# A change to a kernel

A Trainium2 kernel in raw Bass. Each change is traced through the code before it is run; then its result is given, and at the end why.

## The inputs

From the reference program:

~~~python
D_MODEL = 1024
BATCH = 1
SEQ = 256
DEPTH = 1
DEC_BATCH = 8
DEC_SEQ = 8
PAST_LEN = 2048
PAGE_SIZE = 128
D_CONF = D_MODEL
CONF_KERNEL = 31
D_SSM = D_MODEL
SSM_HEAD_DIM = 64
SSM_HEADS = D_SSM // SSM_HEAD_DIM
SSM_GROUPS = 2
SSM_HPG = SSM_HEADS // SSM_GROUPS
SSM_STATE = 128
SSM_CONV = 4
SSD_CHUNK = 128
XBC_DIM = D_SSM + 2 * SSM_GROUPS * SSM_STATE
D_MIX = D_CONF + D_SSM
IN_COLS = 2 * D_CONF + D_SSM + XBC_DIM + SSM_HEADS
MOE_GROUPS = 4
EXPERTS_PER_GROUP = 8
N_EXPERTS = MOE_GROUPS * EXPERTS_PER_GROUP
TOP_K_INNER = 2
D_EXPERT = D_MODEL // 2
EPS = 1e-6
kernel_name = 'hymba_conformer_ssd_hmoe_step'
~~~

The reference program's inputs, by name, type and shape:

~~~text
x_prompt: float32 [1, 256, 1024]
x_sample: float32 [8, 8, 1024]
state_conf_conv: float32 [1, 8, 30, 1024]
state_ssm_conv: float32 [1, 8, 3, 1536]
state_ssm: float32 [1, 8, 16, 64, 128]
ln_mix: float32 [1, 1024]
w_in: float32 [1, 1024, 4624]
conf_dw_w: float32 [1, 31, 1024]
conf_dw_b: float32 [1, 1024]
conf_ln_g: float32 [1, 1024]
conf_ln_b: float32 [1, 1024]
ssm_conv_w: float32 [1, 4, 1536]
ssm_conv_b: float32 [1, 1536]
ssm_dt_bias: float32 [1, 16]
ssm_a_log: float32 [1, 16]
ssm_d: float32 [1, 16]
ssm_norm_g: float32 [1, 1024]
w_out: float32 [1, 2048, 1024]
ln_ffn: float32 [1, 1024]
router_group_w: float32 [1, 1024, 4]
router_group_b: float32 [1, 4]
router_expert_w: float32 [1, 4, 1024, 8]
router_expert_b: float32 [1, 4, 8]
expert_w_gate: float32 [1, 32, 1024, 512]
expert_w_up: float32 [1, 32, 1024, 512]
expert_w_down: float32 [1, 32, 512, 1024]
ln_final: float32 [1024]
~~~

## The kernel

This version passes the check below. Parts that the changes do not touch are left out, as marked.

~~~python
from contextlib import ExitStack
import concourse.bass as bass
from concourse import mybir
ALU = mybir.AluOpType
ACT = mybir.ActivationFunctionType
AX = mybir.AxisListType
F32 = mybir.dt.float32
I32 = mybir.dt.int32
P = 128
D = 1024
KD = D // P
TP = 256
NB, TB = 8, 8
TS = NB * TB
T = TP + TS
TILES = [(0, 128), (128, 128), (256, 64)]
NC = D // P
KW = 31
HIST = KW - 1
SW = 4
SH = SW - 1
H, HD, NS, G = 16, 64, 128, 2
XBC = D + 2 * G * NS
XC_N = XBC // P
C_UA, C_UB, C_Z, C_X, C_DT = 0, D, 2 * D, 3 * D, 3 * D + XBC
SEQ_W = HIST + TB
U_W = HIST + TP + NB * SEQ_W
XSEQ_W = SH + TB
X_W = SH + TP + NB * XSEQ_W
EPS = 1e-6
NE, EG, NG = 32, 8, 4
FE = 512
CAP = 64
MAXPASS = T // CAP
NC_POOL = 6
BIG = 8192.0
R = 6
UNIT = 4096
UNITS = ["ub0", "ua0", "ub1", "ua1", "x0", "x1", "x2", "z0", "z1", "o0", "o1", "o2", "o3"]
N_MIX = len(UNITS)
R_DWB, R_LNG, R_LNB, R_NG, N_PAR = KW, KW + 1, KW + 2, KW + 3, KW + 4
def bank_jobs():
    jobs = [(("xt", r, q), "dve") for r in range(3) for q in range(2)]
# ... lines 44 to 61 left out
    for r in range(3):
# ... lines 63 to 65 left out
        if r == 0:
            jobs += [(("var",), "act")]
        if r > 0:
            jobs += [(("eb", r, q), "act") for q in range(2 if r < 2 else 1)]
        if r == 1:
            jobs += [(("hpT", q), "act") for q in range(2)]
        if r == 1:
            jobs += [(("yo", q), "dve") for q in range(2)]
        if r < 2:
            jobs += [((kind, r, q), "act" if r == 0 else "dve") for kind in ("yd", "st") for q in range(2)]
    jobs += [(("yds",), "dve")]
    for c in range(NC):
        jobs += [(("h0T", c, q), "act") for q in range(2)]
        jobs += [(("sts", c, q), "dve") for q in range(2)]
        jobs += [(("yos", c), "dve")]
    jobs += [(("rms",), "act")]
    jobs += [(("rms1",), "act")]
    jobs += [(("out", r, q), "dve") for r in range(2) for q in range(2)] + [(("outs",), "dve")]
    jobs += [(("h2", r, q), "dve") for r in range(3) for q in range(2)]
    jobs += [(("lg",), "dve"), (("rank",), "dve"), (("slots",), "dve")]
    return jobs
JOBS = bank_jobs()
J = {name: n for n, (name, _) in enumerate(JOBS)}
RANK = {}
# ... lines 90 to 92 left out
def build(nc, A, O):
    hn_dram = nc.dram_tensor("hn_scratch", (T, D), F32).ap()
    ye_dram = nc.dram_tensor("ye_scratch", (T * 4, D // 2), F32).ap()
    with ExitStack() as ctx:
        def sb(name, shape, dt=F32):
            return ctx.enter_context(nc.sbuf_tensor(name, shape, dt))
        sems = {}
        def S(name):
            if name not in sems:
                sems[name] = ctx.enter_context(nc.semaphore("s_" + name))
            return sems[name]
        bank = [ctx.enter_context(nc.psum_tensor(f"bank{i}", [P, 512], F32)) for i in range(8)]
        ring = sb("ring", [P, R, UNIT])
        xt = sb("xt", [P, 3, D])
# ... lines 107 to 110 left out
        vv = sb("vv", [P, NC, T])
        xc = sb("xc", [P, XC_N, T])
        yt = sb("yt", [P, NC, T])
        flat = lambda t: t[:, :, :].rearrange("p c t -> p (c t)")
        zf, vf, xcf, yf = flat(zz), flat(vv), flat(xc), flat(yt)
        ident = sb("ident", [P, P])
        tri = sb("tri", [P, P])
        later = sb("later", [P, P])
        before = sb("before", [P, P])
# ... lines 120 to 131 left out
        ssq = sb("ssq", [P, 8])
        rst = sb("rst", [P, 8])
# ... lines 134 to 161 left out
        ebs = ra[:, 2048:2560].rearrange("p (c i) -> p c i", c=NC)
# ... lines 163 to 172 left out
        hn = xcf[:, 0:3 * D].rearrange("p (r d) -> p r d", r=3)
# ... lines 174 to 180 left out
        rbias = zf[:, 2336:2372]
        gfin = vf[:, 0:D]
        at = [4096]
        def moe(n):
            at[0] += n
            assert at[0] <= NC * U_W + KD * T
            return ra[:, at[0] - n:at[0]]
        r3 = lambda t: t.rearrange("p (r n) -> p r n", r=3)
        lg = r3(moe(3 * 36))
        e1, e2, aa, pos = (r3(moe(3 * NE)) for _ in range(4))
        og, sg4, t4 = (r3(moe(3 * NG)) for _ in range(3))
        le, o1, o2, s8, t8 = (r3(moe(3 * EG)) for _ in range(5))
# ... lines 193 to 205 left out
        M_SSUM, M_G1, M_M1, M_M2, M_E, M_R, M_W1, M_W2, M_S1, M_S2, M_T = range(11)
        def toks(r):
            return slice(TILES[r][0], TILES[r][0] + TILES[r][1])
        def bc(ap, shape):
            return ap.to_broadcast(shape)
        def wait(eng, sem, value):
            if isinstance(value, int) and value <= 0:
                return
            eng.wait_ge(sem, value)
        def wait_apart(eng, sem, value):
            eng.wait_ge(S("ident"), 1)
            eng.wait_ge(sem, value)
        filled = S("filled")
        free = {"act": S("act_read"), "dve": S("dve_read")}
        def take(pe, *name):
            n = J[name]
            if n >= 8:
                pe.wait_ge(free[JOBS[n - 8][1]], RANK[n - 8] + 1)
            return bank[n % 8]
        def got(eng, *name):
            eng.wait_ge(filled, J[name] + 1)
            return bank[J[name] % 8]
        def read_of(name):
            n = J[name]
            return free[JOBS[n][1]], RANK[n] + 1
        def after_read(eng, *name):
            eng.wait_ge(*read_of(name))
        ring_in = [S(f"ring_in{s}") for s in range(R)]
        def landed(eng, unit):
            n = UNITS.index(unit)
            eng.wait_ge(ring_in[n % R], 16 * (n // R + 1))
            return ring[:, n % R, :]
# ... lines 238 to 243 left out
        def expert_src(m, e):
            w = [A["expert_w_gate"], A["expert_w_up"], A["expert_w_down"]][m % 3]
            v = w[0, bass.ds(e, 1)].rearrange("e a b -> (e a) b")
            return v.rearrange("(p k) f -> p (k f)", p=P)
        @block.sync
        def _(sp_):
            def load_x(r, sem):
                t0, n = TILES[r]
                src = A["x_prompt"][0, t0:t0 + n, :] if r < 2 else A["x_sample"].rearrange("b t d -> (b t) d")
                sp_.dma_start(xt[0:n, r, :], src).then_inc(sem, 16)
            for r in range(3):
                load_x(r, S(f"x_in{r}"))
            sp_.dma_start(lnmix[:, :], A["ln_mix"].rearrange("a (p k) -> (a p) k", k=KD)).then_inc(S("mix_in"), 16)
            last = {"ub0": ("in", "a", 3), "ua0": ("in", "a", 3), "ub1": ("in", "a", 7), "ua1": ("in", "a", 7),
                    "x0": ("in", "x", 3), "x1": ("in", "x", 7), "x2": ("in", "x", 11),
                    "z0": ("in", "z", 3), "z1": ("in", "z", 7)}
            col = {"ub": C_UB, "ua": C_UA, "x": C_X, "z": C_Z}
            def slot_free(n):
                if n >= R:
                    old = UNITS[n - R]
                    if old == "o3":
                        sp_.wait_ge(filled, J[("outs",)] + 1)
                    elif old[0] == "o":
                        sp_.wait_ge(S("wo_used"), int(old[1]) + 1)
                    else:
                        sp_.wait_ge(filled, J[last[old]] + 1)
            for n, unit in enumerate(UNITS):
                slot_free(n)
# ... lines 272 to 274 left out
                else:
                    c0 = col[kind] + 512 * i
                    dst, src = ring[:, n % R, :].rearrange("p (k c) -> p k c", k=KD), w_in[:, :, c0:c0 + 512]
                sp_.dma_start(dst, src).then_inc(ring_in[n % R], 16)
                if n == 1:
                    ld = lambda dst, src: sp_.dma_start(dst, src).then_inc(S("par_in"), 16)
                    ld(pst[0:KW, :], A["conf_dw_w"][0])
                    for row, name in ((R_DWB, "conf_dw_b"), (R_LNG, "conf_ln_g"), (R_LNB, "conf_ln_b"),
# ... lines 283 to 289 left out
            def first_expert_unit(m):
                slot_free(N_MIX + m)
                sp_.dma_start(ring[:, u_slot[m], :], expert_src(m, m // 3)).then_inc(ring_in[u_slot[m]], 16)
            pair = lambda t, c: t[0, :, 2 * c:2 * c + 2].rearrange("b h p n -> (h p) b n")
            for c in range(NC):
# ... lines 295 to 313 left out
            with sp_.Fori(1, NE // 2) as i:
                for m in range(R):
                    b = m // 3
                    sp_.wait_ge(S("gu_done") if m % 3 < 2 else S("dn_done"), 2 * i + b - 1)
                    sp_.dma_start(ring[:, u_slot[m], :], expert_src(m, 2 * i + b)).then_inc(ring_in[u_slot[m]], 16)
            sp_.wait_ge(S("count_ready"), 1)
            over = sp_.value_load(mcount[0:1, 0:1], min_val=0, max_val=T)
            with sp_.If(over > CAP):
                sp_.wait_ge(S("dn_done"), NE)
                with sp_.Fori(0, MAXPASS - 1) as q:
                    with sp_.Fori(0, NE) as e:
                        sp_.wait_ge(S("sl_next"), q * NE + e + 1)
                        for m in range(3):
                            sp_.dma_start(ring[:, m, :], expert_src(m, e)).then_inc(S("sl_w"), 16)
            sp_.wait_ge(S("ye_all"), 1)
            sp_.wait_ge(S("dn_done"), NE)
            ye_tok = ye_dram.rearrange("(t c) n -> t (c n)", c=4)
            for r, (t0, n) in enumerate(TILES):
                sp_.dma_start(ring[0:n, r, 0:2 * D], ye_tok[t0:t0 + n, :]).then_inc(S("ye_in"), 16)
            for r, (t0, n) in enumerate(TILES):
                sp_.wait_ge(S("y_final"), r + 1)
                dst = O["y_prompt"][0, t0:t0 + n, :] if r < 2 else O["y_sample"].rearrange("b t d -> (b t) d")
                sp_.dma_start(dst, xt[0:n, r, :]).then_inc(S("y_out"), 16)
            sp_.wait_ge(S("y_out"), 48)
            sp_.wait_ge(S("hp_out"), 16)
        @block.gpsimd
        def _(pool):
            own = [0]
            def link(ins):
                own[0] += 1
                ins.then_inc(S("pool_own"), 1)
                pool.wait_ge(S("pool_own"), own[0])
            pool.memset(rst[:, :], 1.0)
            link(pool.memset(ssq[:, :], 0.0))
            pool.memset(ssq[:, 7:8], EPS).then_inc(S("eps"), 1)
            for m in (ident, before, later):
                pool.memset(m[:, :], 0.0)
# ... lines 351 to 354 left out
            sel = lambda o, pat, op, fill, base, cm: pool.affine_select(
                out=o, in_=o, compare_op=op, fill=fill, base=base, pattern=pat, channel_multiplier=cm)
            sel(ident[:, :], [[-1, P]], ALU.not_equal, 1.0, 0, 1).then_inc(S("ident"), 1)
            sel(tri[:, :], [[1, P]], ALU.is_ge, 0.0, 0, -1)
            sel(later[:, :], [[1, P]], ALU.is_ge, 1.0, 0, -1)
# ... lines 360 to 410 left out
            for r, (t0, n) in enumerate(TILES):
# ... lines 412 to 416 left out
                pool.tensor_tensor(xw[0:n, :].rearrange("p (h c) -> p h c", h=H),
                                   xdt[0:n, r, :].rearrange("p (h c) -> p h c", h=H),
                                   bc(dte[0:n, :].unsqueeze(2), [n, H, HD]), ALU.mult).then_inc(S("xw"), 1)
                after_read(pool, "cb", r)
                pool.wait_ge(S("segexp"), 4 * r + 4)
# ... lines 422 to 426 left out
            for g in range(NG):
                pool.dma_start(wr[:, :, NG + EG * g:NG + EG * g + EG],
                               A["router_expert_w"][0, g].rearrange("(p k) n -> p k n", k=KD))\
                    .then_inc(S("wr_in"), 16)
            pool.dma_start(rbias[:, 0:NG], A["router_group_b"].to_broadcast([P, NG])).then_inc(S("wr_in"), 16)
            pool.dma_start(rbias[:, NG:], A["router_expert_b"].rearrange("a g e -> a (g e)").to_broadcast([P, NE]))\
                .then_inc(S("wr_in"), 16)
# ... lines 434 to 447 left out
            def carry_wait(w):
                pool.tensor_tensor(wait_word[:, w:w + 1], halfrow, halfrow, ALU.add)
            def gather_dma(b):
                pool.indirect_dma_start(gat[b], None, hn_dram[:, :],
                                        bass.IndirectOffsetOnAxis(ap=gcur[b][0:CAP, 0:1], axis=0),
                                        bounds_check=T - 1, oob_is_err=False).then_inc(S(f"gath{b}"), 16)
            def scatter_dma(b, sem):
                pool.indirect_dma_start(ye_dram[:, :], bass.IndirectOffsetOnAxis(ap=scur[b][:, 0:1], axis=0),
                                        yo[b], None, bounds_check=4 * T - 1, oob_is_err=False)\
                    .then_inc(sem, 16)
# ... lines 458 to 460 left out
            def expert(i, b):
                e = 2 * i + b
                wait(pool, S("xg_T"), e)
                pool.tensor_copy(gcur[1 - b], gidx[:, bass.ds(e + 1, 1)])
                wait(pool, S(f"scat{b}"), 16 * i)
                pool.tensor_copy(scur[b], sidx[:, bass.ds(e, 1)]).then_inc(S("cur"), 1)
                pool.wait_ge(S("cur"), e + 2)
                carry_wait(0)
                gather_dma(1 - b)
                pool.wait_ge(S("yo"), e + 1)
                carry_wait(1)
                scatter_dma(b, S(f"scat{b}"))
# ... lines 473 to 503 left out
        def _(pe):
            pe.wait_ge(S("ident"), 1)
            for r, (t0, n) in enumerate(TILES):
                pe.wait_ge(S("xn"), r + 1)
                for q in range(2):
# ... lines 509 to 511 left out
                    ins.then_inc(filled, 1)
            pe.wait_ge(*read_of(("xt", 2, 1)))
            def project(name, unit, c):
                pt = take(pe, *name)
                if unit is None:
                    w, m = wdt, H
                else:
                    w, m = landed(pe, unit).rearrange("p (k c) -> p k c", k=KD)[:, :, P * c:P * c + P], P
                for k in range(KD):
                    ins = pe.matmul(pt[0:m, 0:T], w[:, k, :], ht[:, k, :], start=k == 0, stop=k == KD - 1)
                ins.then_inc(filled, 1)
# ... lines 523 to 671 left out
            pt = take(pe, "yds")
            for k in range(NC):
                for hh in range(2):
                    hd = 2 * k + hh
                    ins = pe.matmul(pt[64 * hh:64 * hh + 64, TS * k:TS * k + TS],
                                    xdt[0:TS, 2, HD * hd:HD * hd + HD], segs[:, hd, :], start=True, stop=True)
            ins.then_inc(filled, 1)
            pe.wait_ge(S("xw"), 3)
            pe.wait_ge(S("bm"), 1)
            for c in range(NC):
                g = c // 4
                pe.wait_ge(S(f"h0_in{c}"), 16)
                for q in range(2):
                    pt = take(pe, "h0T", c, q)
                    for k in range(4):
                        ins = pe.transpose(pt[:, P * k:P * k + P], h0[c][:, 4 * q + k, :], ident[:, :])
                    ins.then_inc(filled, 1)
                for q in range(2):
                    pt = take(pe, "sts", c, q)
                    pe.matmul(pt[:, :].rearrange("p (b n) -> p b n", b=4),
                              xw[32 * q:32 * q + 32, P * c:P * c + P],
                              bm[32 * q:32 * q + 32, :, NS * g:NS * g + NS], start=True, stop=True)\
                        .then_inc(filled, 1)
                after_read(pe, "h0T", c, 1)
                pt = take(pe, "yos", c)
                for b in range(NB):
                    ins = pe.matmul(pt[:, TB * b:TB * b + TB], h0t[c % 2][:, b, :],
                                    xc[:, NC + G + g, TP + TB * b:TP + TB * b + TB], start=True, stop=True)
                ins.then_inc(filled, 1)
            pe.wait_ge(S("ysq"), 1)
            for g, name in enumerate(("rms", "rms1")):
                pt = take(pe, name)
                for k in range(4):
                    ins = pe.matmul(pt[:, 0:T], ones[:, :], sq[:, 4 * g + k, :], start=k == 0, stop=k == 3)
                ins.then_inc(filled, 1)
            ob = [take(pe, "out", r, q) for r in range(2) for q in range(2)] + [take(pe, "outs")]
            for c in range(2 * NC):
                w = landed(pe, f"o{c // 4}").rearrange("p (c n) -> p c n", c=4)[:, c % 4, :]
                if c == 0:
                    pe.wait_ge(S("v_done"), 1)
                if c == NC:
                    pe.wait_ge(S("y_done"), 1)
                mix = vv[:, c, :] if c < NC else yt[:, c - NC, :]
                last = c == 2 * NC - 1
                for r in range(2):
                    for q in range(2):
                        ins = pe.matmul(ob[2 * r + q][:, :], mix[:, toks(r)], w[:, 512 * q:512 * q + 512],
                                        start=c == 0, stop=last)
                        if last:
                            ins.then_inc(filled, 1)
                for q in range(2):
                    ins = pe.matmul(ob[4][64 * q:64 * q + 64, :], mix[:, toks(2)], w[:, 512 * q:512 * q + 512],
                                    start=c == 0, stop=last)
                if last:
                    ins.then_inc(filled, 1)
                elif c % 4 == 3:
                    ins.then_inc(S("wo_used"), 1)
            for r, (t0, n) in enumerate(TILES):
                pe.wait_ge(S("hn"), r + 1)
                for q in range(2):
                    pt = take(pe, "h2", r, q)
                    for k in range(4):
                        ins = pe.transpose(pt[:, P * k:P * k + n], hn[0:n, r, 4 * q + k:D:KD], ident[0:n, 0:n])
                    ins.then_inc(filled, 1)
            pe.wait_ge(S("wr_in"), 16 * 7)
            after_read(pe, "h2", 2, 1)
            pt = take(pe, "lg")
            for r, (t0, n) in enumerate(TILES):
                for k in range(KD):
                    ins = pe.matmul(pt[0:n, 36 * r:36 * r + 36], h2t[:, k, t0:t0 + n], wr[:, k, :],
                                    start=k == 0, stop=k == KD - 1)
            ins.then_inc(filled, 1)
            pe.wait_ge(S("chosen"), 1)
# ... lines 745 to 751 left out
            def slot_values(pt):
                for n_, (r, w) in enumerate([(r, w) for r in range(3) for w in range(2)]):
                    n = TILES[r][1]
                    ins = pe.matmul(pt[:, 0:3 * NE], osel[0:n, r, w, :],
                                    val[w][0:n, r, :, :].rearrange("p c e -> p (c e)"), start=n_ == 0, stop=n_ == 5)
                return ins
# ... lines 758 to 761 left out
            def tokens_T(b):
                for k in range(KD):
                    ins = pe.transpose(bank[2 + b][:, CAP * k:CAP * k + CAP], gat[b][:, k:D:KD], ident[0:CAP, 0:CAP])
                return ins
            def carry_wait(b):
                pe.transpose(bank[2 + b][:, 0:P], ident[:, :], ident[:, :])
            def gate_up(b, wg, wu):
                for k in range(KD):
                    st = dict(start=k == 0, stop=k == KD - 1)
                    pe.matmul(bank[b][0:CAP, :], xgt[b][:, k, :], wg[:, FE * k:FE * k + FE], **st)
                    ins = pe.matmul(bank[b][CAP:P, :], xgt[b][:, k, :], wu[:, FE * k:FE * k + FE], **st)
                return ins
            def hidden_T(b):
                for k in range(4):
                    ins = pe.transpose(bank[4 + b][:, CAP * k:CAP * k + CAP], hid[b][:, k:FE:4], ident[0:CAP, 0:CAP])
                return ins
            def down(b, wd):
                for k in range(4):
                    for q in range(2):
                        ins = pe.matmul(bank[6 + b][CAP * q:CAP * q + CAP, :], hidt[b][:, k, :],
                                        wd[:, D * k + 512 * q:D * k + 512 * q + 512], start=k == 0, stop=k == 3)
                return ins
            pe.wait_ge(S("gath0"), 16)
            tokens_T(0).then_inc(S("xg_T"), 1)
            def expert(i, b):
# ... lines 787 to 791 left out
                wait(pe, S("hid"), e - 1)
                gate_up(b, ring[:, m[0], :], ring[:, m[1], :]).then_inc(S("gu_done"), 1)
                pe.wait_ge(S(f"gath{1 - b}"), 16 * (i + 1 + b))
                wait(pe, S("xgt"), e)
# ... lines 796 to 802 left out
                wait(pe, S("yo"), e - 1)
                down(b, ring[:, m[2], :]).then_inc(S("dn_done"), 1)
            for b in range(2):
                expert(0, b)
# ... lines 807 to 810 left out
            with pe.If(over > CAP):
                pe.wait_ge(S("xgt"), NE + 1)
                pe.wait_ge(S("yo"), NE)
                with pe.Fori(0, MAXPASS - 1) as q:
# ... lines 815 to 817 left out
                    with pe.Fori(0, NE) as e:
# ... lines 819 to 823 left out
                        pe.wait_ge(S("sl_w"), 48 * (n + 1))
                        gate_up(0, ring[:, 0, :], ring[:, 1, :]).then_inc(S("sl_gu"), 1)
                        wait_apart(pe, S("sl_hid"), n + 1)
                        hidden_T(0).then_inc(S("sl_hT"), 1)
                        pe.wait_ge(S("sl_hidt"), n + 1)
                        down(0, ring[:, 2, :]).then_inc(S("sl_dn"), 1)
        @block.scalar
        def _(act):
            act.wait_ge(S("eps"), 1)
            for r, (t0, n) in enumerate(TILES):
# ... lines 834 to 836 left out
                act.wait_ge(S("sq"), r + 1)
            act.activation(rst[:, 0:3], ssq[:, 0:3], ACT.Sqrt, scale=1.0 / D, bias=ssq[:, 7:8]).then_inc(S("rt"), 1)
            ld = lambda dst, src: act.dma_start(dst, src).then_inc(S("ssm_in"), 16)
            row = lambda name, n: A[name][0:1, :].to_broadcast([P, n])
            ld(dtb[:, :], row("ssm_dt_bias", H))
# ... lines 842 to 878 left out
            act.activation(dtr, pt[0:H, 0:T], ACT.Copy).then_inc(free["act"], 1)
            def rows_out(dst, pt, q):
                act.activation(dst[:, 512 * q:512 * q + 512], pt[0:dst.shape[0], :], ACT.Copy)\
                    .then_inc(free["act"], 1)
            for c in range(XC_N):
                pt = got(act, "in", "x", c)
                act.activation(xb[:, c, SH:SH + TP], pt[:, 0:TP], ACT.Copy)
                act.activation(xs[:, c, :], pt[:, TP:T], ACT.Copy).then_inc(free["act"], 1)
                if c == 0:
                    pt = got(act, "dtT")
# ... lines 889 to 922 left out
            act.wait_ge(S("dt_abs"), 1)
            act.activation(sp[:, 1, :], sp[:, 0, :], ACT.Exp, scale=-1.0).then_inc(S("dt_exp"), 1)
            act.wait_ge(S("v_mean"), 1)
            act.wait_ge(S("x_out"), 16 * (1 + SH))
            act.activation(yt[:, :, :], vv[:, :, :], ACT.Square).then_inc(S("vsq"), 1)
            c4 = lambda t: t[:, :].rearrange("p (c i) -> p c i", c=4)
            for r, (t0, n) in enumerate(TILES):
                after_read(act, "acum", r)
                if r > 0:
                    act.wait_ge(S("xw"), r)
                act.activation(dte[0:n, :], na[0:n, H:2 * H], ACT.Exp, scale=-1.0).then_inc(S("dte"), 1)
                v = seg if r < 2 else segs
                for q in range(4):
# ... lines 936 to 968 left out
            for c in range(NC):
                if c >= 2:
                    act.wait_ge(filled, J[("yos", c - 2)] + 1)
                for q in range(2):
                    pt = got(act, "h0T", c, q)
                    act.activation(h0t[c % 2][:, 4 * q:4 * q + 4, :], pt[:, :].rearrange("p (b n) -> p b n", b=4),
                                   ACT.Copy).then_inc(free["act"], 1)
            act.wait_ge(S("gated"), 1)
            act.activation(sq, yt[:, :, :], ACT.Square).then_inc(S("ysq"), 1)
            for g, name in enumerate(("rms", "rms1")):
                pt = got(act, name)
                act.activation(rs[:, g, :], pt[:, 0:T], ACT.Sqrt, scale=1.0 / (D // G), bias=ssq[:, 7:8])\
                    .then_inc(free["act"], 1)
            def rms_rows(sem_in, sem_sq, sem_rt):
                for r, (t0, n) in enumerate(TILES):
                    act.wait_ge(sem_in, r + 1)
                    act.activation(yf[0:n, D:2 * D], xt[0:n, r, :], ACT.Square, accum_out=ssq[0:n, r:r + 1])\
                        .then_inc(sem_sq, 1)
                    act.wait_ge(sem_sq, r + 1)
                act.activation(rst[:, 0:3], ssq[:, 0:3], ACT.Sqrt, scale=1.0 / D, bias=ssq[:, 7:8]).then_inc(sem_rt, 1)
            rms_rows(S("x2"), S("sq2"), S("rt2"))
            act.dma_start(gfin, A["ln_final"].rearrange("(a d) -> a d", a=1).to_broadcast([P, D])).then_inc(S("gfin_in"), 16)
            for r, (t0, n) in enumerate(TILES):
                act.wait_ge(S("hn"), r + 1)
                act.dma_start(hn_dram[t0:t0 + n, :], hn[0:n, r, :]).then_inc(S("hn_out"), 16)
            act.wait_ge(S("g_in"), 1)
            act.activation(sg4[:, :, :], sg4[:, :, :], ACT.Exp).then_inc(S("g_exp"), 1)
            act.wait_ge(S("e_in"), 1)
            act.activation(cols[:, M_E, :], cols[:, M_T, :], ACT.Exp).then_inc(S("e_exp"), 1)
            def expert(i, b):
                e = 2 * i + b
                act.wait_ge(S("gu_done"), e + 1)
                wait(act, S("hid"), e - 1)
                act.activation(sil[b], bank[b][0:CAP, :], ACT.Silu).then_inc(S("sil"), 1)
                act.wait_ge(S("hid_T"), e + 1)
                wait(act, S("dn_done"), e - 1)
                act.activation(hidt[b], bank[4 + b][:, 0:4 * CAP].rearrange("p (k s) -> p k s", k=4), ACT.Copy)\
                    .then_inc(S("hidt"), 1)
# ... lines 1007 to 1012 left out
            with act.If(over > CAP):
                with act.Fori(0, MAXPASS - 1) as q:
                    with act.Fori(0, NE) as e:
                        n = q * NE + e
                        act.wait_ge(S("sl_gu"), n + 1)
                        act.activation(sil[0], bank[0][0:CAP, :], ACT.Silu).then_inc(S("sl_sil"), 1)
                        act.wait_ge(S("sl_hT"), n + 1)
                        act.activation(hidt[0], bank[4][:, 0:4 * CAP].rearrange("p (k s) -> p k s", k=4), ACT.Copy)\
                            .then_inc(S("sl_hidt"), 1)
            rms_rows(S("x3"), S("sq3"), S("rt3"))
            act.wait_ge(S("keep_out"), 16)
            act.wait_ge(S("u_out"), 16 * (1 + NB))
        @block.vector
        def _(dve):
            own = [0]
            def link(ins):
                own[0] += 1
                ins.then_inc(S("dve_own"), 1)
                dve.wait_ge(S("dve_own"), own[0])
            tt_ = lambda out, a, b, op: dve.tensor_tensor(out, a, b, op)
            stt = lambda out, a, s_, b, op0, op1: dve.scalar_tensor_tensor(out=out, in0=a, scalar=s_, in1=b,
                                                                           op0=op0, op1=op1)
            dve.wait_ge(S("rt"), 1)
# ... lines 1036 to 1040 left out
            for r, (t0, n) in enumerate(TILES):
                for q in range(2):
                    pt = got(dve, "xt", r, q)
                    v = pt[:, :].rearrange("p (k t) -> p k t", k=4)[:, :, 0:n]
                    tt_(ht[:, 4 * q:4 * q + 4, toks(r)], v,
                        bc(lnmix[:, 4 * q:4 * q + 4].unsqueeze(2), [P, 4, n]), ALU.mult).then_inc(free["dve"], 1)
            def conv(src, dst, w, bias_row, taps, chunks, ready, sem, step):
                n = 0
                for c0 in range(0, chunks, 2):
                    ready(c0 + 1)
                    for k in range(taps):
                        for c in (c0, c0 + 1):
# ... lines 1053 to 1056 left out
                            else:
                                dve.wait_ge(step, n if k == taps - 1 and c > c0 else n - 1)
                                ins = stt(o, v, w[:, c, k:k + 1], o, ALU.mult, ALU.add)
                            if k < taps - 1:
# ... lines 1061 to 1064 left out
            after_read(dve, "par")
            conv(u, vv, par, R_DWB, KW, NC, lambda c: dve.wait_ge(S("glu"), c + 1), S("conv"), S("tap"))
            after_read(dve, "dtT")
            dve.wait_ge(S("ssm_in"), 16 * 5)
            dve.wait_ge(S("consts"), 1)
            link(tt_(dtk[:, :, :], dtk[:, :, :], bc(dtb[:, :].unsqueeze(1), [P, 3, H]), ALU.add))
            d48 = dtk[:, :, :].rearrange("p r h -> p (r h)")
            stt(sp[:, 0, :], d48, -1.0, d48, ALU.mult, ALU.max).then_inc(S("dt_abs"), 1)
            dve.wait_ge(S("u_out"), 16 * (1 + NB))
            conv(xb, xc, spar, SW, SW, XC_N, lambda c: after_read(dve, "in", "x", c), S("xconv"), S("xtap"))
            seqs = lambda t, c: t[:, c, TP:T].rearrange("p (b t) -> p b t", b=NB)
            def conv_seqs(src, dst, w, bias_row, taps, chunks, sem, step):
                n = 0
                for k in range(taps):
# ... lines 1079 to 1111 left out
            for r, (t0, n) in enumerate(TILES):
                sg, m_tri = (seg, tri) if r < 2 else (segs, trib)
                for q in range(2):
                    pt = got(dve, "xT", r, q)
                    tt_(xdt[0:n, r, 512 * q:512 * q + 512].rearrange("p (h c) -> p h c", h=8),
                        pt[0:n, :].rearrange("p (h c) -> p h c", h=8),
                        bc(dtk[0:n, r, 8 * q:8 * q + 8].unsqueeze(2), [n, 8, HD]), ALU.mult).then_inc(free["dve"], 1)
                pt = got(dve, "bT", r)
                dve.tensor_copy(bt[0:n, r, :], pt[0:n, 0:G * NS]).then_inc(free["dve"], 1)
                pt = got(dve, "acum", r)
                dve.tensor_scalar(na[0:n, :], pt[0:n, 0:2 * H], -1.0, None, ALU.mult).then_inc(free["dve"], 1)
                pt = got(dve, "cb", r)
                tt_(cbm[0:n, :, 0:n], pt[0:n, 0:2 * P].rearrange("p (g i) -> p g i", g=G)[:, :, 0:n],
                    bc(m_tri[0:n, 0:n].unsqueeze(1), [n, G, n]), ALU.mult).then_inc(free["dve"], 1)
                after_read(dve, "cb", r)
                for q in range(4):
# ... lines 1128 to 1138 left out
                if r == 0:
                    after_read(dve, "var")
                    link(dve.reciprocal(yt[:, 0, :], yt[:, 0, :]))
                    tt_(vv[:, :, :], vv[:, :, :], bc(yt[:, 0:1, :], [P, NC, T]), ALU.mult).then_inc(S("v_norm"), 1)
                c4 = lambda t: t[:, :].rearrange("p (c i) -> p c i", c=4)
                if r == 1:
# ... lines 1145 to 1167 left out
            pt = got(dve, "yds")
            dve.tensor_copy(yt[:, :, TP:T], pt[:, :].rearrange("p (c i) -> p c i", c=NC)).then_inc(free["dve"], 1)
            after_read(dve, "yds")
            after_read(dve, "eb", 2, 0)
            for c in range(NC):
                for q in range(2):
                    pt = got(dve, "sts", c, q)
                    for k in range(4):
                        b = 4 * q + k
                        v = h0[c][:, b, :]
                        ins = stt(v, v, ebs[:, c, TB * b + TB - 1:TB * b + TB], pt[:, P * k:P * k + P],
                                  ALU.mult, ALU.add)
                    ins.then_inc(free["dve"], 1)
                after_read(dve, "sts", c, 1)
                dve.sem_inc(S("h0_new"), 1)
                pt = got(dve, "yos", c)
                if c >= 1:
                    dve.wait_ge(S("dve_own"), own[0])
                tt_(ebs[:, c, :], ebs[:, c, :], pt[:, 0:TS], ALU.mult).then_inc(free["dve"], 1)
                after_read(dve, "yos", c)
                tt_(yt[:, c, TP:T], yt[:, c, TP:T], ebs[:, c, :], ALU.add)
            link(dve.tensor_copy(rst[:, 6:7], rst[:, 0:1]))
            for c in range(NC):
                ins = stt(yt[:, c, :], xc[:, c, :], dsk[:, c:c + 1], yt[:, c, :], ALU.mult, ALU.add)
            link(ins)
            tt_(yt[:, :, :], yt[:, :, :], zz[:, :, :], ALU.mult).then_inc(S("gated"), 1)
            for g, name in enumerate(("rms", "rms1")):
                after_read(dve, name)
                link(dve.reciprocal(rs[:, g, :], rs[:, g, :]))
                for k in range(4):
                    c = 4 * g + k
                    ins = stt(yt[:, c, :], yt[:, c, :], par[:, c, R_NG:R_NG + 1], rs[:, g, :], ALU.mult, ALU.mult)
            ins.then_inc(S("y_done"), 1)
            dve.wait_ge(S("x_again"), 48)
            for r in range(2):
                for q in range(2):
                    pt = got(dve, "out", r, q)
                    v = xt[:, r, 512 * q:512 * q + 512]
                    tt_(v, v, pt[:, :], ALU.add).then_inc(free["dve"], 1)
                after_read(dve, "out", r, 1)
                dve.sem_inc(S("x2"), 1)
            pt = got(dve, "outs")
            for q in range(2):
                v = xt[0:TS, 2, 512 * q:512 * q + 512]
                ins = tt_(v, v, pt[64 * q:64 * q + 64, :], ALU.add)
            ins.then_inc(free["dve"], 1)
            after_read(dve, "outs")
            dve.sem_inc(S("x2"), 1)
            dve.wait_ge(S("rt2"), 1)
            link(dve.reciprocal(rst[:, 3:6], rst[:, 0:3]))
            for r, (t0, n) in enumerate(TILES):
                dve.tensor_scalar(hn[0:n, r, :], xt[0:n, r, :], rst[0:n, 3 + r:4 + r], None, ALU.mult)\
                    .then_inc(S("hn"), 1)
            for r, (t0, n) in enumerate(TILES):
                for q in range(2):
                    pt = got(dve, "h2", r, q)
                    v = pt[:, :].rearrange("p (k t) -> p k t", k=4)[:, :, 0:n]
                    tt_(h2t[:, 4 * q:4 * q + 4, toks(r)], v,
                        bc(lnffn[:, 4 * q:4 * q + 4].unsqueeze(2), [P, 4, n]), ALU.mult).then_inc(free["dve"], 1)
            link(dve.memset(lg[:, :, :], 0.0))
            dve.wait_ge(S("rconst"), 1)
            pt = got(dve, "lg")
            tt_(lg[:, 0:2, :], pt[:, 0:72].rearrange("p (r n) -> p r n", r=2), bc(rbias.unsqueeze(1), [P, 2, 36]), ALU.add)
            tt_(lg[0:TS, 2, :], pt[0:TS, 72:108], rbias[0:TS, :], ALU.add).then_inc(free["dve"], 1)
            after_read(dve, "lg")
            def col(n):
                return cols[:, n, :]
            def wide(n, w):
                return bc(cols[:, n, :].unsqueeze(2), [P, 3, w])
            def first_max(vals, w, mx, out, desc, tmp_):
                link(dve.tensor_reduce(col(mx), vals, AX.X, ALU.max))
                link(tt_(tmp_, vals, wide(mx, w), ALU.is_equal))
                link(tt_(tmp_, tmp_, bc(desc.unsqueeze(1), [P, 3, w]), ALU.mult))
                link(dve.tensor_reduce(col(M_T), tmp_, AX.X, ALU.max))
                link(tt_(out, tmp_, wide(M_T, w), ALU.is_equal))
# ... lines 1243 to 1256 left out
            link(dve.tensor_reduce(col(M_G1), sg4, AX.X, ALU.add))
            link(dve.reciprocal(col(M_G1), col(M_G1)))
            dve.wait_ge(S("e_exp"), 1)
            link(dve.tensor_scalar(col(M_R), col(M_E), 1.0, None, ALU.add))
            link(dve.reciprocal(col(M_R), col(M_R)))
            link(tt_(col(M_W1), col(M_G1), col(M_R), ALU.mult))
            link(tt_(col(M_W2), col(M_W1), col(M_E), ALU.mult))
            for g in range(NG):
                for ee, oo in ((e1, o1), (e2, o2)):
                    tt_(ee[:, :, EG * g:EG * g + EG], oo, bc(og[:, :, g:g + 1], [P, 3, EG]), ALU.mult)
            link(dve.tensor_copy(t8, o1))
            for ee in (e1, e2):
                link(dve.memset(ee[TS:P, 2, :], 0.0))
            tt_(aa, e1, e2, ALU.add).then_inc(S("chosen"), 1)
            pt = got(dve, "rank")
            dve.tensor_copy(pos, pt[:, 0:3 * NE].rearrange("p (r n) -> p r n", r=3))
            dve.tensor_copy(cnt, pt[:, 3 * NE:4 * NE]).then_inc(free["dve"], 1)
            after_read(dve, "rank")
            link(dve.tensor_reduce(cols[:, M_T, 0:1], cnt, AX.X, ALU.max))
            dve.tensor_copy(mcount, cols[:, M_T, 0:1]).then_inc(S("count_ready"), 1)
            dve.wait_ge(S("count_ready"), 1)
            for ee, m in ((e1, M_S1), (e2, M_S2)):
                link(tt_(t32, ee, pos, ALU.mult))
                link(dve.tensor_reduce(col(m), t32, AX.X, ALU.add))
# ... lines 1281 to 1286 left out
            def slot_select():
                for r in range(3):
                    for w, m in enumerate((M_S1, M_S2)):
                        ins = dve.tensor_scalar(osel[:, r, w, :], slotno, cols[:, m, r:r + 1], None, ALU.is_equal)
                return ins
            def slot_indices(pt):
                dve.tensor_scalar(gidx[:, 0:NE], pt[:, 0:NE], BIG, None, ALU.add)
                dve.tensor_scalar(sidx[:, 0:NE], pt[:, NE:2 * NE], 2.0, halfrow, ALU.mult, ALU.add)
                return dve.tensor_copy(wsl[:, 0:NE], pt[:, 2 * NE:3 * NE])
# ... lines 1296 to 1299 left out
            def tokens(b):
                return tt_(xgt[b], bank[2 + b][:, :].rearrange("p (k s) -> p k s", k=KD),
                           bc(lnffn[:, :].unsqueeze(2), [P, KD, CAP]), ALU.mult)
            dve.wait_ge(S("xg_T"), 1)
            tokens(0).then_inc(S("xgt"), 1)
            def expert(i, b):
                e = 2 * i + b
                dve.wait_ge(S("sil"), e + 1)
                wait(dve, S("hid_T"), e - 1)
                tt_(hid[b], sil[b], bank[b][CAP:P, :], ALU.mult).then_inc(S("hid"), 1)
                dve.wait_ge(S("xg_T"), e + 2)
                wait(dve, S("gu_done"), e)
                tokens(1 - b).then_inc(S("xgt"), 1)
                dve.wait_ge(S("dn_done"), e + 1)
                wait(dve, S(f"scat{b}"), 16 * i)
                dve.tensor_scalar(yo[b], bank[6 + b][:, :], wsl[:, bass.ds(e, 1)], None, ALU.mult)\
                    .then_inc(S("yo"), 1)
# ... lines 1317 to 1322 left out
            with dve.If(over > CAP):
                dve.wait_ge(S("scat0"), 16 * NE // 2)
                with dve.Fori(0, MAXPASS - 1) as q:
# ... lines 1326 to 1334 left out
                    with dve.Fori(0, NE) as e:
                        n = q * NE + e
                        dve.wait_ge(S("sl_xT"), n + 1)
                        tokens(0).then_inc(S("sl_x"), 1)
                        dve.wait_ge(S("sl_sil"), n + 1)
                        tt_(hid[0], sil[0], bank[0][CAP:P, :], ALU.mult).then_inc(S("sl_hid"), 1)
                        dve.wait_ge(S("sl_dn"), n + 1)
                        dve.tensor_scalar(yo[0], bank[6][:, :], wsl[:, bass.ds(e, 1)], None, ALU.mult)\
                            .then_inc(S("sl_y"), 1)
            dve.wait_ge(S("ye_in"), 48)
            for r, (t0, n) in enumerate(TILES):
                link(tt_(xt[0:n, r, :], xt[0:n, r, :], ring[0:n, r, 0:D], ALU.add))
                tt_(xt[0:n, r, :], xt[0:n, r, :], ring[0:n, r, D:2 * D], ALU.add).then_inc(S("x3"), 1)
            dve.wait_ge(S("rt3"), 1)
            link(dve.reciprocal(rst[:, 3:6], rst[:, 0:3]))
            dve.wait_ge(S("gfin_in"), 16)
            for r, (t0, n) in enumerate(TILES):
                stt(xt[0:n, r, :], xt[0:n, r, :], rst[0:n, 3 + r:4 + r], gfin[0:n, :], ALU.mult, ALU.mult)\
                    .then_inc(S("y_final"), 1)
_INS = ["x_prompt", "x_sample", "state_conf_conv", "state_ssm_conv", "state_ssm", "ln_mix", "w_in", "conf_dw_w",
        "conf_dw_b", "conf_ln_g", "conf_ln_b", "ssm_conv_w", "ssm_conv_b", "ssm_dt_bias", "ssm_a_log", "ssm_d",
        "ssm_norm_g", "w_out", "ln_ffn", "router_group_w", "router_group_b", "router_expert_w", "router_expert_b",
        "expert_w_gate", "expert_w_up", "expert_w_down", "ln_final"]
_OUTS = [("y_prompt", (1, TP, D)), ("y_sample", (NB, TB, D)), ("new_conf_conv_prompt", (1, 1, HIST, D)),
         ("new_ssm_conv_prompt", (1, 1, SH, XBC)), ("new_ssm_prompt", (1, 1, H, HD, NS)),
         ("new_conf_conv_sample", (1, NB, HIST, D)), ("new_ssm_conv_sample", (1, NB, SH, XBC)),
         ("new_ssm_sample", (1, NB, H, HD, NS))]
def kernel(**inputs):
    import numpy as _np
# ... lines 1364 to 1366 left out
    arrays, ins, outs = {}, {}, {}
    for name in _INS:
        a = _np.ascontiguousarray(inputs[name])
        arrays[f"in_{name}"] = a
        ins[name] = nc.dram_tensor(f"in_{name}", a.shape, mybir.dt.from_np(a.dtype), kind="ExternalInput").ap()
    for name, shape in _OUTS:
        outs[name] = nc.dram_tensor(f"out_{name}", shape, F32, kind="ExternalOutput").ap()
# ... lines 1374 to 1377 left out
~~~

## The check

Each version is built for the chip and then run in the instruction-level simulator with its race detector on. The run must end, and the outputs must be finite and agree with the reference within bounds. A version can fail by a data race, a semaphore race, a deadlock, NaN or inf, wrong values, a read of memory that it has not written, or a refusal by the build. The simulator fills memory that was never written with NaN and refuses most reads of bytes that still belong to an earlier tile.

## Change 1, to the kernel above

~~~diff
--- before.py
+++ after.py
@@ -74,8 +74,10 @@
         if r < 2:
             jobs += [((kind, r, q), "act" if r == 0 else "dve") for kind in ("yd", "st") for q in range(2)]
     jobs += [(("yds",), "dve")]
+    jobs += [(("h0T", 0, q), "act") for q in range(2)]
     for c in range(NC):
-        jobs += [(("h0T", c, q), "act") for q in range(2)]
+        if c + 1 < NC:
+            jobs += [(("h0T", c + 1, q), "act") for q in range(2)]
         jobs += [(("sts", c, q), "dve") for q in range(2)]
         jobs += [(("yos", c), "dve")]
     jobs += [(("rms",), "act")]
@@ -329,7 +331,7 @@
             sp_.wait_ge(S("dn_done"), NE)
             ye_tok = ye_dram.rearrange("(t c) n -> t (c n)", c=4)
             for r, (t0, n) in enumerate(TILES):
-                sp_.dma_start(ring[0:n, r, 0:2 * D], ye_tok[t0:t0 + n, :]).then_inc(S("ye_in"), 16)
+                sp_.dma_start(ring[0:n, r, 0:2 * D], ye_tok[t0:t0 + n, :]).then_inc(S(f"ye_in{r}"), 16)
             for r, (t0, n) in enumerate(TILES):
                 sp_.wait_ge(S("y_final"), r + 1)
                 dst = O["y_prompt"][0, t0:t0 + n, :] if r < 2 else O["y_sample"].rearrange("b t d -> (b t) d")
@@ -678,14 +680,19 @@
             ins.then_inc(filled, 1)
             pe.wait_ge(S("xw"), 3)
             pe.wait_ge(S("bm"), 1)
-            for c in range(NC):
-                g = c // 4
+            def states_T(c):
                 pe.wait_ge(S(f"h0_in{c}"), 16)
                 for q in range(2):
                     pt = take(pe, "h0T", c, q)
                     for k in range(4):
                         ins = pe.transpose(pt[:, P * k:P * k + P], h0[c][:, 4 * q + k, :], ident[:, :])
                     ins.then_inc(filled, 1)
+            for c in range(NC):
+                g = c // 4
+                if c == 0:
+                    states_T(0)
+                if c + 1 < NC:
+                    states_T(c + 1)
                 for q in range(2):
                     pt = take(pe, "sts", c, q)
                     pe.matmul(pt[:, :].rearrange("p (b n) -> p b n", b=4),
@@ -705,33 +712,33 @@
                     ins = pe.matmul(pt[:, 0:T], ones[:, :], sq[:, 4 * g + k, :], start=k == 0, stop=k == 3)
                 ins.then_inc(filled, 1)
             ob = [take(pe, "out", r, q) for r in range(2) for q in range(2)] + [take(pe, "outs")]
-            for c in range(2 * NC):
-                w = landed(pe, f"o{c // 4}").rearrange("p (c n) -> p c n", c=4)[:, c % 4, :]
+            def out_rows(c, r, q):
+                w = landed(pe, f"o{c // 4}").rearrange("p (c n) -> p c n", c=4)[:, c % 4, 512 * q:512 * q + 512]
+                mix = vv[:, c, toks(r)] if c < NC else yt[:, c - NC, toks(r)]
+                dst = ob[2 * r + q][:, :] if r < 2 else ob[4][64 * q:64 * q + 64, :]
+                return pe.matmul(dst, mix, w, start=c == 0, stop=c == 2 * NC - 1)
+            for c in range(2 * NC - 4):
                 if c == 0:
                     pe.wait_ge(S("v_done"), 1)
                 if c == NC:
                     pe.wait_ge(S("y_done"), 1)
-                mix = vv[:, c, :] if c < NC else yt[:, c - NC, :]
-                last = c == 2 * NC - 1
-                for r in range(2):
-                    for q in range(2):
-                        ins = pe.matmul(ob[2 * r + q][:, :], mix[:, toks(r)], w[:, 512 * q:512 * q + 512],
-                                        start=c == 0, stop=last)
-                        if last:
-                            ins.then_inc(filled, 1)
+                for r in range(3):
+                    for q in range(2):
+                        ins = out_rows(c, r, q)
+                if c % 4 == 3:
+                    ins.then_inc(S("wo_used"), 1)
+            for r in range(3):
                 for q in range(2):
-                    ins = pe.matmul(ob[4][64 * q:64 * q + 64, :], mix[:, toks(2)], w[:, 512 * q:512 * q + 512],
-                                    start=c == 0, stop=last)
-                if last:
-                    ins.then_inc(filled, 1)
-                elif c % 4 == 3:
-                    ins.then_inc(S("wo_used"), 1)
-            for r, (t0, n) in enumerate(TILES):
-                pe.wait_ge(S("hn"), r + 1)
+                    for c in range(2 * NC - 4, 2 * NC):
+                        ins = out_rows(c, r, q)
+                    if r < 2 or q == 1:
+                        ins.then_inc(filled, 1)
+            for r, (t0, n) in enumerate(TILES):
+                pe.wait_ge(S("x2"), r + 1)
                 for q in range(2):
                     pt = take(pe, "h2", r, q)
                     for k in range(4):
-                        ins = pe.transpose(pt[:, P * k:P * k + n], hn[0:n, r, 4 * q + k:D:KD], ident[0:n, 0:n])
+                        ins = pe.transpose(pt[:, P * k:P * k + n], xt[0:n, r, 4 * q + k:D:KD], ident[0:n, 0:n])
                     ins.then_inc(filled, 1)
             pe.wait_ge(S("wr_in"), 16 * 7)
             after_read(pe, "h2", 2, 1)
@@ -1019,7 +1026,13 @@
                         act.wait_ge(S("sl_hT"), n + 1)
                         act.activation(hidt[0], bank[4][:, 0:4 * CAP].rearrange("p (k s) -> p k s", k=4), ACT.Copy)\
                             .then_inc(S("sl_hidt"), 1)
-            rms_rows(S("x3"), S("sq3"), S("rt3"))
+            for r, (t0, n) in enumerate(TILES):
+                act.wait_ge(S("x3"), r + 1)
+                act.activation(yf[0:n, D:2 * D], xt[0:n, r, :], ACT.Square, accum_out=ssq[0:n, r:r + 1])\
+                    .then_inc(S("sq3"), 1)
+                act.wait_ge(S("sq3"), r + 1)
+                act.activation(rst[:, r:r + 1], ssq[:, r:r + 1], ACT.Sqrt, scale=1.0 / D, bias=ssq[:, 7:8])\
+                    .then_inc(S("rt3"), 1)
             act.wait_ge(S("keep_out"), 16)
             act.wait_ge(S("u_out"), 16 * (1 + NB))
         @block.vector
@@ -1185,8 +1198,8 @@
                     dve.wait_ge(S("dve_own"), own[0])
                 tt_(ebs[:, c, :], ebs[:, c, :], pt[:, 0:TS], ALU.mult).then_inc(free["dve"], 1)
                 after_read(dve, "yos", c)
-                tt_(yt[:, c, TP:T], yt[:, c, TP:T], ebs[:, c, :], ALU.add)
-            link(dve.tensor_copy(rst[:, 6:7], rst[:, 0:1]))
+                ins = tt_(yt[:, c, TP:T], yt[:, c, TP:T], ebs[:, c, :], ALU.add)
+            link(ins)
             for c in range(NC):
                 ins = stt(yt[:, c, :], xc[:, c, :], dsk[:, c:c + 1], yt[:, c, :], ALU.mult, ALU.add)
             link(ins)
@@ -1213,22 +1226,24 @@
             ins.then_inc(free["dve"], 1)
             after_read(dve, "outs")
             dve.sem_inc(S("x2"), 1)
-            dve.wait_ge(S("rt2"), 1)
-            link(dve.reciprocal(rst[:, 3:6], rst[:, 0:3]))
-            for r, (t0, n) in enumerate(TILES):
-                dve.tensor_scalar(hn[0:n, r, :], xt[0:n, r, :], rst[0:n, 3 + r:4 + r], None, ALU.mult)\
-                    .then_inc(S("hn"), 1)
             for r, (t0, n) in enumerate(TILES):
                 for q in range(2):
                     pt = got(dve, "h2", r, q)
                     v = pt[:, :].rearrange("p (k t) -> p k t", k=4)[:, :, 0:n]
                     tt_(h2t[:, 4 * q:4 * q + 4, toks(r)], v,
                         bc(lnffn[:, 4 * q:4 * q + 4].unsqueeze(2), [P, 4, n]), ALU.mult).then_inc(free["dve"], 1)
+            dve.wait_ge(S("rt2"), 1)
+            link(dve.reciprocal(rst[:, 3:6], rst[:, 0:3]))
+            for r, (t0, n) in enumerate(TILES):
+                dve.tensor_scalar(hn[0:n, r, :], xt[0:n, r, :], rst[0:n, 3 + r:4 + r], None, ALU.mult)\
+                    .then_inc(S("hn"), 1)
             link(dve.memset(lg[:, :, :], 0.0))
             dve.wait_ge(S("rconst"), 1)
             pt = got(dve, "lg")
-            tt_(lg[:, 0:2, :], pt[:, 0:72].rearrange("p (r n) -> p r n", r=2), bc(rbias.unsqueeze(1), [P, 2, 36]), ALU.add)
-            tt_(lg[0:TS, 2, :], pt[0:TS, 72:108], rbias[0:TS, :], ALU.add).then_inc(free["dve"], 1)
+            for r, (t0, n) in enumerate(TILES):
+                ins = stt(lg[0:n, r, :], pt[0:n, 36 * r:36 * r + 36], rst[0:n, 3 + r:4 + r], rbias[0:n, :],
+                          ALU.mult, ALU.add)
+            ins.then_inc(free["dve"], 1)
             after_read(dve, "lg")
             def col(n):
                 return cols[:, n, :]
@@ -1263,8 +1278,8 @@
             link(tt_(col(M_W2), col(M_W1), col(M_E), ALU.mult))
             for g in range(NG):
                 for ee, oo in ((e1, o1), (e2, o2)):
-                    tt_(ee[:, :, EG * g:EG * g + EG], oo, bc(og[:, :, g:g + 1], [P, 3, EG]), ALU.mult)
-            link(dve.tensor_copy(t8, o1))
+                    ins = tt_(ee[:, :, EG * g:EG * g + EG], oo, bc(og[:, :, g:g + 1], [P, 3, EG]), ALU.mult)
+            link(ins)
             for ee in (e1, e2):
                 link(dve.memset(ee[TS:P, 2, :], 0.0))
             tt_(aa, e1, e2, ALU.add).then_inc(S("chosen"), 1)
@@ -1341,16 +1356,24 @@
                         dve.wait_ge(S("sl_dn"), n + 1)
                         dve.tensor_scalar(yo[0], bank[6][:, :], wsl[:, bass.ds(e, 1)], None, ALU.mult)\
                             .then_inc(S("sl_y"), 1)
-            dve.wait_ge(S("ye_in"), 48)
-            for r, (t0, n) in enumerate(TILES):
+            def add_experts(r):
+                n = TILES[r][1]
+                dve.wait_ge(S(f"ye_in{r}"), 16)
                 link(tt_(xt[0:n, r, :], xt[0:n, r, :], ring[0:n, r, 0:D], ALU.add))
                 tt_(xt[0:n, r, :], xt[0:n, r, :], ring[0:n, r, D:2 * D], ALU.add).then_inc(S("x3"), 1)
-            dve.wait_ge(S("rt3"), 1)
-            link(dve.reciprocal(rst[:, 3:6], rst[:, 0:3]))
-            dve.wait_ge(S("gfin_in"), 16)
-            for r, (t0, n) in enumerate(TILES):
+            def final_norm(r):
+                n = TILES[r][1]
+                dve.wait_ge(S("rt3"), r + 1)
+                link(dve.reciprocal(rst[:, 3 + r:4 + r], rst[:, r:r + 1]))
                 stt(xt[0:n, r, :], xt[0:n, r, :], rst[0:n, 3 + r:4 + r], gfin[0:n, :], ALU.mult, ALU.mult)\
                     .then_inc(S("y_final"), 1)
+            dve.wait_ge(S("gfin_in"), 16)
+            add_experts(0)
+            add_experts(1)
+            final_norm(0)
+            add_experts(2)
+            final_norm(1)
+            final_norm(2)
 _INS = ["x_prompt", "x_sample", "state_conf_conv", "state_ssm_conv", "state_ssm", "ln_mix", "w_in", "conf_dw_w",
         "conf_dw_b", "conf_ln_g", "conf_ln_b", "ssm_conv_w", "ssm_conv_b", "ssm_dt_bias", "ssm_a_log", "ssm_d",
         "ssm_norm_g", "w_out", "ln_ffn", "router_group_w", "router_group_b", "router_expert_w", "router_expert_b",
~~~

### Trace

1. The hunks in order.
- `bank_jobs`: h0T of c+1 moves ahead of sts/yos of c; bank numbers shift inside the state loop.
- SP: `ye_in` becomes `ye_in{r}`, three semaphores of 16.
- PE: `states_T(c)` called one chunk ahead.
- PE output projection: c = 0..11 as before, then for each (r, q) the last four c; touches `ob`, `yt`, `vv`, `wo_used`, `filled`.
- PE h2: transposes `xt` after `x2` instead of `hn` after `hn`.
- ACT tail: a Sqrt per tile into `rst[:, r:r+1]`, `rt3` counts 1..3.
- DVE: `link(ins)` replaces a dummy copy to `rst[:, 6:7]`.
- DVE: `hn` moves after the h2 reads; `lg` is scaled by `rst[0:n, 3+r:4+r]`.
- DVE: `t8` dummy copy replaced by `link(ins)`.
- DVE tail: `add_experts` and `final_norm` interleaved.

2. Do job order and PE order agree? Relative positions are h0T0: 0,1; h0T1: 2,3; sts0: 4,5; yos0: 6; h0T2: 7,8; sts1: 9,10; yos1: 11; h0T3: 12,13; sts2: 14,15; yos2: 16. PE calls states_T(0), states_T(1), sts0, yos0, states_T(2), sts1, yos1, and so on; at c=7 no states_T, then sts7, yos7. `filled` rises in the same order. ACT still reads h0T by c and DVE reads sts, yos by c, so RANK orders match. The job total is unchanged (2 + 14 + 24 = 40), so later jobs keep their banks.

3. Can the lookahead deadlock? Job 12 (h0T3) waits for the read of job 4 (sts0), which DVE does without any later PE work. Job 15 (sts2, q=1) waits for job 7 (h0T2), whose ACT copy waits `filled, J[("yos", c - 2)] + 1`, yos0 at position 6, already issued by PE. Job 16 waits for job 8, the same way. At c=7 the last pieces wait likewise on earlier items. No cycle. `h0t[c % 2]` is overwritten only after yos c-2, and DVE overwrites `h0[c]` only after sts c is filled, which follows h0T c on PE. The allocation of `h0` and the loads on SP are left out and not guessed at.

4. DVE `link(ins)` after the yos loop: `ins` is the add of c=7. VectorE's queue is strict FIFO, and the wait on `dve_own` is on the last add's completion, so the stt over `yt` follows all eight adds. Closed.

5. Output projection counts. `wo_used` increments at c = 3, 7, 11: three, as before (c = 15 was `last`). `filled` increments at (0,0), (0,1), (1,0), (1,1) and (2,1): five, in the order out, out, out, out, outs. `y_done` is waited at c=8, inside range(12). `start` remains at c=0 for each destination, and `ob[4]` halves sit on partitions 0-63 and 64-127, different quadrants; the Trainium skill's PSUM page makes groups in different quadrants independent. `landed` for o3 waits slot 0 at 48. The numbers are right.

6. But what do the early `filled` increments let loose? Question: does anything that starts after out(0,1) overwrite an operand of the matmuls still to come? The chain: PE increments `filled` for (0,0) and (0,1) after c = 12..15 of r=0. DVE does `tt_(v, v, pt[:, :], ALU.add)` on both, then `after_read(dve, "out", r, 1)` and `dve.sem_inc(S("x2"), 1)`. ACT in `rms_rows(S("x2"), S("sq2"), S("rt2"))` does `act.wait_ge(sem_in, r + 1)`, met at x2 = 1 for r=0, then writes `yf[0:n, D:2 * D]` with the Square.
`yf` is `flat(yt)`, so that write covers columns 1024 to 2047 of the 2560 columns of `yt`, on 128 partitions. Channel c-8 of `yt` sits at 320*(c-8): ch3 960-1279, ch4 1280-1599, ch5 1600-1919, ch6 1920-2239, ch7 2240-2559.

7. PE at that time: after (0,1) it runs r=1, q=0, c = 12, 13, 14, 15, then r=1 q=1, then r=2 q=0 and q=1. `mix = ... yt[:, c - NC, toks(r)]`: c=12, r=1 reads columns 1280+128 = 1408 to 1535; c=13 reads 1728 to 1855; c=14 reads 2048 to 2175; c=15 reads 2368 to 2495. r=2 reads 1536-1599 for c=12, 1856-1919 for c=13, 2176-2239 for c=14. The reads of c=12 and c=13 for r=1 and r=2 lie inside 1024-2047.

8. Is there an order? ACT waits only on `x2` 1, which depends on PE through `filled` of out(0,1) and not on outs. PE's remaining 16 matmuls wait on nothing from ACT. So ACT's write of `yf[0:128, 1024:2048]` and PE's reads of the same bytes are unordered. Before the change, the (r, q) loop ran inside c: out(0,1) was counted at c=15, when only channel 7 (2240 and up) was still to be read, outside 1024-2047. The earlier channels preceded that increment in PE's in-order stream. The reordering removes that protection. The scratch in `rms_rows` is not moved by the diff. This is a race on SBUF; if ACT were quick, the sums for r=1 or r=2 would also be wrong.

9. The rest, briefly. h2 on `xt`: `x2` r+1 follows the completed adds via `after_read`, so PE reads finished rows. The row scale commutes with the router product, and `stt` on `lg` takes PSUM data, an SBUF scalar and SBUF bias, which is one PSUM tensor input; `rst[:, 3:6]` is linked first. `h2t` is now written while ACT may still be squaring into `yf`; its placement is left out, so that is undecided. `link(ins)` after the e1/e2 products is FIFO-safe.

10. Tail: `ye_in{r}` 16 each; `rt3` r+1 follows the Sqrt of column r; `final_norm(0)` comes after `add_experts(1)`, no cycle since ACT needs only x3 = 1 for it. `gfin_in` is waited first. Closed.

11. Weighing: the state loop, counts, h2 and tail hold on the printed lines. The fault met first is ACT's Square into `yf[:, D:2 * D]` against PE's late reads of `yt` channels 4 and 5 for r=1 and r=2, with no semaphore between them on any schedule. The race detector should report it before a value comparison is made.

Verdict before the run: it fails with a data race (chance of passing: 4 in 100).

### Result

The version failed with a data race.

~~~text
RaceCondition: Single-core race (core 0)
WRITE(yt) without proper synchronization with prior op READ(yt) which is PE instruction #870, but this WRITE is only synchronized with PE instructions through #861.
Prior Instruction I-1862 :  PE Matmult wait:S[s_ring_in0]>=48 out=[dt.float32@bank7_set:[[512, 64], [1, 512]]] in=[dt.float32@ring_set:[[24576, 128], [1, 512]], dt.float32@yt_set+1536:[[2560, 128], [1, 64]]] start_tensor_calc=False stop_tensor_calc=False tile_size=(128, 64) tile_position=(0, 0) 
Current Instruction I-2585 : ACT Activation wait:S[s_x2]>=1 out=[dt.float32@yt_set+1024:[[2560, 128], [1, 1024]], dt.float32@ssq_set:[[8, 128], [1, 1]]] in=[dt.float32@xt_set:[[3072, 128], [1, 1024]], 0, 1, 0] func=ActivationFunctionType.Square  update:S[s_sq2]++1
~~~

## Trying a fix

Steps 6 to 8 found it: ACT I-2585, released by `s_x2` at 1, squares into `yt` from 1024 while PE I-1862 reads 64 columns from 1536, c=12, r=2. Scratch must be dead by `x2` 1; `hn` rows qualify and also avoid early `h2t` writes.

~~~diff
--- before.py
+++ after.py
@@ -990,5 +990,5 @@
                 for r, (t0, n) in enumerate(TILES):
                     act.wait_ge(sem_in, r + 1)
-                    act.activation(yf[0:n, D:2 * D], xt[0:n, r, :], ACT.Square, accum_out=ssq[0:n, r:r + 1])\
+                    act.activation(hn[0:n, r, :], xt[0:n, r, :], ACT.Square, accum_out=ssq[0:n, r:r + 1])\
                         .then_inc(sem_sq, 1)
                     act.wait_ge(sem_sq, r + 1)
~~~

`hn` lies in `xc`, whose printed PE and VectorE readers precede `x2` 1; VectorE rewrites `hn` only after `rt2`, which follows all three Squares. Counts and space stay unchanged, and `h2t`, wherever it lies, was already live beside `hn`. The risk is an unprinted late user of those `xc` columns, or a second race in the tail that the first one hid. Both look unlikely. Chance of passing: 84 in 100.

The patched version passed the check.

The run confirms that `hn` is free for the three Squares and that nothing else in the patched version fails; it does not show where `h2t` lies, and it was not run on a chip. The patch cures the fault and gives up no part of the change. "Scratch must be dead by `x2` 1" is too strict: keeping `yf` and waiting on `filled` for `("outs",)` before the first Square would order this pair too (not run; if `h2t` overlaps that part of `yf`, its early writes would still be unordered against the Squares).

## Why change 1 failed

The rule is that a write by one engine to bytes that another engine reads first must be ordered after that read by semaphores, directly or through other engines; it comes from the message and the code. The Trainium skill's architecture page calls unsynchronised access by independent engines a real hazard, so a chip could get wrong projection sums (not run). In the passing kernel c was the outer loop, so the early `filled` left just channel 7 unread, outside the scratch.

The trace in hindsight. Steps 6 to 8 decided it and hold.

Step 3 left the allocation and loads of `h0` open, and step 9 left the place of `h2t` open, both on left-out lines. The patched version keeps the lookahead over `h0`, so the simulator accepts it there. It also keeps the early writes of `h2t`, but with the Square moved to `hn`, so whether `h2t` overlaps the old scratch in `yf` stays open.

To carry over. When a matmul loop is reordered so that some outputs are signalled before others, check every consumer released by the early signal for writes, scratch included, that overlap operands of the matmuls still to run, including through flat aliases such as `yf` of `yt`.
